# A change to a kernel

A Trainium2 kernel in raw Bass. Each change is traced through the code before it is run; then its result is given, and at the end why.

## The inputs

From the reference program:

~~~python
D_MODEL = 1024
BATCH = 1
SEQ = 1024
DEPTH = 1
GMLP_WIDTH = 512
GMLP_GROUPS = 8
GMLP_HEAD = GMLP_WIDTH // GMLP_GROUPS
CHUNK = 128
S5_WIDTH = 256
S5_GROUP_CH = 16
S5_GROUPS = S5_WIDTH // S5_GROUP_CH
S5_STATE = 64
P_TOTAL = 2 * GMLP_WIDTH + S5_WIDTH + 2 * D_MODEL
N_EXPERTS = 16
CAPACITY_FACTOR = 2
EXPERT_FF = 2048
EPS = 1e-6
HEAD_DIM = 128
HEADS_PER_GROUP = 4
DILATION_GROUPS = ((128, 1), (512, 4), (2048, 16))
N_GROUPS = 3
ATT_WIDTH = HEADS_PER_GROUP * HEAD_DIM
QKV_WIDTH = N_GROUPS * ATT_WIDTH
BAND_BLOCK = 128
LRU_WIDTH = D_MODEL
LRU_BLOCKS = 16
LRU_BLOCK_DIM = LRU_WIDTH // LRU_BLOCKS
CONV_WIDTH = 4
LRU_C = 8.0
N_BRANCHES = 2
NORM_EPS = 1e-6
NEG_INF = -1e30
SPLIT_SIZES = (QKV_WIDTH, QKV_WIDTH, QKV_WIDTH, ATT_WIDTH, LRU_WIDTH, LRU_WIDTH, N_BRANCHES * D_MODEL)
IN_WIDTH = 3 * QKV_WIDTH + ATT_WIDTH + 2 * LRU_WIDTH + N_BRANCHES * D_MODEL
_drawn_inputs = setup_inputs
def setup_inputs(seed=0):
    out = dict(first_inputs(seed))
    for name, value in second_inputs(seed + 1).items():
        if name != "x":
            out[name + "_2"] = value
    return out
def setup_inputs(seed=0):
    import zlib
    import numpy as np
    out = dict(_drawn_inputs(seed))
    spreads = {}
    factors = {'norm1_g': 3.227,
     'b_gate': 8.0,
     'gmlp_ln_g': 6.155,
     'gmlp_ln_b': 5.856,
     's5_lam_re': 200.0,
     's5_lam_im': 24.304,
     's5_log_dt': 79.424,
     's5_b_re': 149.784,
     's5_b_im': 140.304,
     's5_c_re': 172.504,
     's5_c_im': 107.4,
     's5_b_glu': 23.855,
     'norm2_g': 4.029,
     'final_g': 2.755,
     'b_mod_2': 4.299,
     'g_pre_2': 3.155,
     'conv_b_2': 6.723,
     'b_rg_2': 64.0,
     'b_ig_2': 64.0,
     'g_post_2': 11.455}
    for name, (base, spread) in spreads.items():
        noise = np.random.default_rng([zlib.crc32(name.encode()), seed]).standard_normal(out[name].shape)
        drawn = base * np.exp(spread * noise) if base else spread * noise
        out[name] = __import__('jax').numpy.asarray(drawn.astype(out[name].dtype))
    for name, factor in factors.items():
        out[name] = (out[name] * factor).astype(out[name].dtype)
    return out
~~~

## The kernel

This version passes the check below. Parts that the changes do not touch are left out, as marked.

~~~python
from contextlib import ExitStack
import numpy as np
import concourse.bass as bass
from concourse import mybir
F32 = mybir.dt.float32
F32R = mybir.dt.float32r
I32 = mybir.dt.int32
U32 = mybir.dt.uint32
ALU = mybir.AluOpType
ACT = mybir.ActivationFunctionType
AX = mybir.AxisListType
N_TOK = 1024
D = 1024
N_EXPERTS = 16
EPS = 1e-6
# ... lines 16 to 75 left out
    def then_inc(self, sem, by):
        return self
def counted(*args, **kwargs):
    return Counted()
class Engine:
    def __init__(self, signals, real):
        self.s, self.real, self.met, self.end = signals, real, {}, ("", 0)
    def wait_ge(self, sem, value):
        if self.met.get(sem, 0) < value:
            self.met[sem] = value
            if self.real is not None:
                self.real.wait_ge(self.s.handle(sem), value)
    def at(self, *key):
        if self.real is not None and key not in self.s.known:
            raise KeyError(key)
        return self.s.known.get(key, ("", 0))
    def inc(self, name, *key):
        sem = self.s.count(name, 1, (name, *key))
        self.end = self.s.known[(name, *key)]
        return sem, 1
    def dma(self, name, *key):
        sem = self.s.count(name, 16, (name, *key))
        name = self.s.known[(name, *key)][0]
        if name not in self.s.dmas:
            self.s.dmas.append(name)
        return sem, 16
    def mark(self, *key):
        self.s.known[key] = self.end
    def last(self):
        return self.end
    def step(self):
        return self.inc(self.STEP, self.s.values.get(self.STEP, 0))
    def evict(self, b, *key, of=None):
        name = f"bank{b}_free"
        fill = self.at(*of)[1] if of else self.met[f"bank{b}_full"]
        assert (name, fill) not in self.s.emptied, (name, fill, key)
        self.s.emptied.add((name, fill))
        self.s.count(name, 1, (name, self.s.values.get(name, 0)))
        self.end = (name, fill)
        if key:
            self.mark(*key)
        return self.s.handle(name), 1
class TensorEngine(Engine):
# ... lines 119 to 125 left out
    def fill(self, b, *key):
        self.s.fills[b] += 1
        name = f"bank{b}_full"
        self.s.count(name, 1, key)
        self.end = self.s.known[key]
        return self.s.handle(name), 1
# ... lines 132 to 165 left out
class Tiles:
# ... lines 167 to 170 left out
        self.bank = [ctx.enter_context(nc.psum_tensor(f"bank{i}", [128, 512], F32)) for i in range(8)]
# ... lines 172 to 176 left out
    def sb(self, name, word, shape, dt=F32):
        size = 1
# ... lines 179 to 200 left out
        self.r1 = sb("r1", const + 1968, [128, 8])
# ... lines 202 to 233 left out
    def first(self):
# ... lines 235 to 270 left out
        self.rows = self.dram("scr_rows", [1024, 1024])
# ... lines 272 to 296 left out
        self.last = (sb("e_last_h", z + 6144, [128, 1024], F32R), sb("e_last_l", z + 7168, [128, 1024], F32R))
# ... lines 298 to 344 left out
        self.o_w = (sb("o_wh", hid, [128, 8, 1024], F32R), sb("o_wl", hid + 8192, [128, 8, 1024], F32R))
        self.o_s = [(sb(f"o_h{i}", spl + 2048 * i, [128, 8, 128], F32R),
                     sb(f"o_l{i}", spl + 1024 + 2048 * i, [128, 8, 128], F32R)) for i in range(2)]
        self.o_raw = [sb(f"o_raw{i}", y + at, [128, 2048]) for i, at in enumerate((20440, 18392))] + self.b_raw
        self.o_junk = sb("o_junk", spl + 4096, [128, 1024])
        self.o_post = sb("o_post", spl + 5120, [128, 1024])
        self.o_x = [sb(f"o_x{i}", y + 16384 + 1024 * i, [128, 1024]) for i in range(2)]
        self.o_r = [sb(f"o_r{i}", y + 18432 + 1024 * i, [128, 1024]) for i in range(2)]
def shaped(a, k):
    return a.rearrange("p (k n) -> p k n", k=k)
def then(e):
    e.wait_ge(*e.last())
    return e
def three(e, out, a, b, first, last):
    e.matmul(out, a[0], b[0], start=first, stop=False)
    e.matmul(out, a[0], b[1], start=False, stop=False)
    return e.matmul(out, a[1], b[0], start=False, stop=last)
# ... lines 362 to 365 left out
def dve_rsqrt(e, ms, root, inv, tmp, out, ready):
    e.wait_ge(*e.at(*ready))
    e.reciprocal(inv, root).then_inc(*e.step())
    then(e).tensor_tensor(tmp, inv, inv, ALU.mult).then_inc(*e.step())
    then(e).scalar_tensor_tensor(tmp, tmp, -0.5, ms, ALU.mult, ALU.mult).then_inc(*e.step())
    then(e).scalar_tensor_tensor(out, tmp, 1.5, inv, ALU.add, ALU.mult).then_inc(*e.step())
# ... lines 372 to 383 left out
def w_tile(high, low, s, k, size=2048):
    return shaped(high[s][:, 0:size], k), shaped(low[s][:, 0:size], k)
def pe_channels(e, t, b, w, cols, hid, half, n_k, key, ready=None, behind=None):
    tok = slice(512 * half, 512 * half + 512)
    e.wait_ge(*e.free(b))
    for kk in range(n_k):
# ... lines 390 to 397 left out
    for kk in range(n_k):
# ... lines 399 to 403 left out
        for half in range(2):
# ... lines 405 to 445 left out
    e.activation(T(9), T(7), ACT.Sin, scale=0.5).then_inc(*e.step())
    e.activation(T(10), T(1), ACT.Tanh, scale=0.5).then_inc(*e.inc("s5_functions"))
# ... lines 448 to 563 left out
    e.activation(si, ph, ACT.Sin, scale=SIN_TURN).then_inc(*e.step())
    e.activation(ka, ph, ACT.Sin, scale=0.5 * SIN_TURN).then_inc(*e.inc("s5_table", b))
# ... lines 566 to 588 left out
def act_s5_turn(e, t, b):
    for d, bk in ((0, S5_BANKS[0]), (1, S5_BANKS[1])):
# ... lines 591 to 595 left out
        e.activation(t.win[:, d, :, 128:192], src[:, :, 0:64], ACT.Copy,
                     scale=-1.0).then_inc(*e.evict(bk, "s5_win", b, d))
# ... lines 598 to 704 left out
    for kk in range(4):
        turn(0, kk)
    for kk in range(8):
# ... lines 708 to 712 left out
    for kk in range(8):
# ... lines 714 to 719 left out
        ct, ab, half, b = slot // 4, slot // 2 % 2, slot % 2, slot // 8
# ... lines 721 to 751 left out
        for half in range(2):
# ... lines 753 to 790 left out
def act_first(e, t):
# ... lines 792 to 802 left out
    def square(i):
# ... lines 804 to 806 left out
        e.activation(t.a_junk[:, (0, 1, 0, 0, 1, 0)[i], :], t.a_x[:, i, :], ACT.Square,
                     accum_out=st[:, 0, i:i + 1]).then_inc(*e.inc("x_squared", i))
    def root(half):
        cols = slice(4 * half, 4 * half + 4)
# ... lines 811 to 813 left out
        at = slice(1024 * part, 1024 * part + 1024)
        e.wait_ge(*e.at(f"w1_part{part}_in"))
        e.activation(t.a_wh[0][:, at], t.a_raw[0][:, at], ACT.Copy).then_inc(*e.inc("w1_round", 0, part))
    def high(half, kk):
# ... lines 818 to 820 left out
        e.activation(t.a_hid[0][:, kk, 512 * half:512 * half + 512], t.bank[b][:, :], ACT.Identity,
                     scale=p["norm1_g"][:, kk:kk + 1]).then_inc(*e.inc("hid_high", half, kk))
# ... lines 823 to 828 left out
    def scale(i):
# ... lines 830 to 854 left out
    for kk in range(8):
# ... lines 856 to 862 left out
        ct, ab, half, b = slot // 4, slot // 2 % 2, slot % 2, slot // 8
# ... lines 864 to 884 left out
        for half in range(2):
# ... lines 886 to 904 left out
        for half in range(2):
# ... lines 906 to 923 left out
def dve_first(e, t):
# ... lines 925 to 937 left out
        cols = slice(4 * half, 4 * half + 4)
# ... lines 939 to 951 left out
        at = slice(1024 * part, 1024 * part + 1024)
# ... lines 953 to 956 left out
    def low(half, kk):
        b, at = 4 + kk % 4, slice(512 * half, 512 * half + 512)
        e.wait_ge(*e.at("pc_in"))
        e.wait_ge(*e.at("hid_high", half, kk))
        e.scalar_tensor_tensor(t.a_hid[1][:, kk, at], t.bank[b][:, :], p["norm1_g"][:, kk:kk + 1],
                               t.a_hid[0][:, kk, at].bitcast(F32), ALU.mult,
                               ALU.subtract).then_inc(*e.evict(b, "hid_made", half, kk, of=("x_turned", half, kk)))
# ... lines 964 to 1017 left out
    then(e).tensor_scalar(st[:, 2, :], mv[:, :, 1], EPS, None, ALU.add).then_inc(*e.inc("v_mean"))
# ... lines 1019 to 1036 left out
    def turn_br_a(kt):
        for half in range(2):
            b, tok = 4 + (2 * kt + half) % 4, slice(512 * half, 512 * half + 512)
            e.wait_ge(*e.at("ba_high", kt, half))
            e.tensor_tensor(t.ba[1][:, kt, tok], t.bank[b][:, :], t.ba[0][:, kt, tok].bitcast(F32),
                            ALU.subtract).then_inc(*e.evict(b, "ba_made", kt, half, of=("ba_turned", kt, half)))
# ... lines 1043 to 1059 left out
        for half in range(2):
            e.wait_ge(*e.at("glu_made", ct, half))
    e.tensor_tensor(t.y_s[:, :, :], t.y_s[:, :, :], t.y_g[:, :, :], ALU.mult).then_inc(*e.inc("y_gated"))
def sp_first(e, t):
# ... lines 1064 to 1083 left out
    for slot in range(32):
        ct, ab, half, n = slot // 4, slot // 2 % 2, slot % 2, slot % 4
# ... lines 1086 to 1090 left out
        e.dma_start(t.sig1[ct, half, ab], t.a_sig[n][:, :]).then_inc(*e.dma(f"sig_out{n}", "first", slot))
# ... lines 1092 to 1106 left out
def act_round_up(e, t, j):
# ... lines 1108 to 1113 left out
    e.activation(t.a_wh[s][:, 0:1536], t.a_raw[i % 2][:, 0:1536], ACT.Copy).then_inc(*e.inc("w2_round", i))
# ... lines 1115 to 1119 left out
def act_round_out(e, t, j):
# ... lines 1121 to 1123 left out
    e.activation(t.a_wo[0][:, :, 256 * j:256 * j + 256], shaped(t.a_raw[i % 2], 8),
                 ACT.Copy).then_inc(*e.inc("w2_round", i))
def dve_low_out(e, t, j):
    i, cols = W2_OUT[j], slice(256 * j, 256 * j + 256)
# ... lines 1128 to 1131 left out
def pe_out(e, t):
    banks = lambda n, b: 4 * (1 - b) + n % 4
    def branch(n, b):
        ct, half = n // 2, n % 2
        j, bk = ct // 2, banks(n, b)
        wt = w_tile(t.a_wh, t.a_wl, j % 2, 6, 1536)
        cols, tok = slice(128 * (ct % 2), 128 * (ct % 2) + 128), slice(512 * half, 512 * half + 512)
# ... lines 1139 to 1144 left out
        for kk in ks:
            rows = [a[:, kk, tok] for a in t.ba] if b else [a[:, kk - 4, tok] for a in t.bb_]
            m = three(e, t.bank[bk][:, :], [a[:, kk, cols] for a in wt], rows, kk == ks[0], kk == ks[-1])
        m.then_inc(*e.fill(bk, "branch", n, b))
# ... lines 1149 to 1156 left out
    def route(tt):
        s = tt % 2
        for j in range(2):
# ... lines 1160 to 1162 left out
            four_transposes(e, t, b, [t.xg[s][:, 512 * j + 128 * i:512 * j + 128 * i + 128] for i in range(4)]
                            ).then_inc(*e.fill(b, "xg_turned", tt, j))
    def logits(tt):
# ... lines 1166 to 1169 left out
        for kk in range(8):
# ... lines 1171 to 1173 left out
        m.then_inc(*(e.fill(7, "logits", tt) if tt == 7 else e.inc("logits", tt)))
    for tt in range(8):
        s = tt % 2
        for half in range(2):
# ... lines 1178 to 1185 left out
            m.then_inc(*e.fill(b, "out", tt, half))
# ... lines 1187 to 1196 left out
    m.then_inc(*e.fill(4, "scores_turned"))
    for half in range(2):
        e.wait_ge(*e.at("mod_made", 4 + half))
        e.wait_ge(*e.free(half))
        e.matmul(t.bank[half][:, :], t.k["ones"], t.acc[:, 2048 + 512 * half:2560 + 512 * half], start=True,
                 stop=True).then_inc(*e.fill(half, "post_summed", half))
# ... lines 1203 to 1207 left out
    m.then_inc(*e.fill(6, "mod_summed"))
# ... lines 1209 to 1212 left out
    m.then_inc(*e.fill(4, "best_turned"))
# ... lines 1214 to 1219 left out
def act_out(e, t):
    st = t.stat
    def split_merged(tt, k0=0, k1=8):
        if tt < 8:
            s = tt % 2
            merged_after(e, tt, k1)
            e.activation(t.mt[s][0][:, k0:k1, :], t.m_t[:, k0:k1, 128 * tt:128 * tt + 128],
                         ACT.Copy).then_inc(*e.inc("merged_high", tt, k0))
# ... lines 1228 to 1237 left out
    def route(tt):
        s = tt % 2
        for j in range(2):
# ... lines 1241 to 1246 left out
            e.activation(t.h2_t[s][:, 4 * j:4 * j + 4, :], t.bank[b][:, :].rearrange("p (k n) -> p k n", n=128),
                         ACT.Copy).then_inc(*e.evict(b, "h2_made", tt, j))
    for tt in range(8):
# ... lines 1250 to 1252 left out
        col = lambda i: st[:, i, tt:tt + 1]
        e.wait_ge(*e.at("x1_half", tt, 1))
        e.wait_ge(*e.at("branch", 15, 1))
        then(e).activation(t.sq[:, :], t.x_slot[tt % 2][:, :], ACT.Square,
                           accum_out=col(8)).then_inc(*e.inc("x1_squared", tt))
        e.wait_ge(*e.at("x1_mean", tt))
        e.activation(col(10), col(9), ACT.Sqrt).then_inc(*e.inc("x1_root", tt))
    route(7)
    for half in range(2):
        e.wait_ge(*e.at("post_summed", half))
        e.wait_ge(*e.at("merged_split", 7, 7))
        e.activation(t.mod_post[:, 512 * half:512 * half + 512], t.bank[half][:, :],
                     ACT.Copy).then_inc(*e.evict(half, "post_taken", half))
def dve_out(e, t):
# ... lines 1267 to 1277 left out
    for n in range(16):
        s = n % 2
        (ga, gb), (ba, bb) = t.a_gate[s], (n % 4, 4 + n % 4)
        for ab in range(2):
            e.wait_ge(*e.at(f"gate_in{s}{ab}", "first", n))
# ... lines 1283 to 1296 left out
        j, kk = 2 * (i // 16) + i % 2, i // 2 % 8
# ... lines 1298 to 1309 left out
    for tt in range(8):
# ... lines 1311 to 1315 left out
        for half in range(2):
# ... lines 1317 to 1330 left out
        col = lambda i: st[:, i, tt:tt + 1]
        e.wait_ge(*e.at("x1_squared", tt))
        e.tensor_scalar(col(9), col(8), 1.0 / D, EPS, ALU.mult, ALU.add).then_inc(*e.inc("x1_mean", tt))
# ... lines 1334 to 1337 left out
        then(e).tensor_scalar(t.xr[s][:, :], xg[:, :], col(13), None, ALU.mult).then_inc(*e.inc("row_made", tt))
    E, ki, sc, best, at, pick = t.r_tiles, t.r_ki, t.r_sc, t.r_best, t.r_at, t.r_pick
# ... lines 1340 to 1351 left out
    halves = lambda a: a.rearrange("p (h i n) -> p h i n", h=2, n=16)
    for half in range(2):
        then(e).tensor_tensor(E[:, 5, :].rearrange("p (i h n) -> p h i n", h=2, n=16)[:, half, :, :],
                              halves(E[:, 1, :])[:, half, :, :],
# ... lines 1356 to 1399 left out
def sp_out(e, t):
# ... lines 1401 to 1414 left out
    def load_gates(n):
        if n < 16:
# ... lines 1417 to 1421 left out
            for q in range(4):
                e.wait_ge(*e.at(f"sig_out{q}", "first", 28 + q))
            for ab in range(2):
                e.dma_start(t.a_gate[s][ab][:, :], t.sig1[n // 2, n % 2, ab]
                            ).then_inc(*e.dma(f"gate_in{s}{ab}", "first", n))
# ... lines 1427 to 1432 left out
    at = 4
# ... lines 1434 to 1462 left out
    for tt in range(8):
# ... lines 1464 to 1473 left out
        e.dma_start(t.rows[128 * tt:128 * tt + 128, :], t.xr[s][:, :]).then_inc(*e.dma(f"rows_out{s}", tt))
# ... lines 1475 to 1497 left out
def act_round_expert(e, t, i):
    if i < N_E_TILES:
# ... lines 1500 to 1502 left out
        e.activation(t.e_wh[s][:, 0:2048], t.e_raw[slot][:, 0:2048], ACT.Copy).then_inc(*e.inc("e_round", i))
# ... lines 1504 to 1510 left out
def pe_experts(e, t):
    def turn_rows(x):
        for j in range(2):
# ... lines 1514 to 1516 left out
            four_transposes(e, t, b, [t.e_rows[:, 512 * j + 128 * i:512 * j + 128 * i + 128] for i in range(4)]
                            ).then_inc(*e.fill(b, "rows_turned", x, j))
    def up_products(i, bank, x, kh, key):
# ... lines 1520 to 1525 left out
        for j in range(4):
            kk = 4 * kh + j
            m = three(e, t.bank[bank][:, :], [a[:, kk, :] for a in t.e_x], [a[:, j, :] for a in wt], kk == 0, kk == 7)
        m.then_inc(*(e.fill(bank, *key) if kh else e.inc("e_half", i)))
        e.mark("e_spent", i)
    def down_products(i, s, j):
# ... lines 1532 to 1538 left out
        for jj in range(2):
            kk = 2 * j + jj
            for n, (a, q) in enumerate(((t.hh, 0), (t.hh, 1), (t.hl, 0))):
                for half in range(2):
                    m = e.matmul(t.bank[4 + half][:, :], a[h][:, kk, :], wt[q][:, jj, 512 * half:512 * half + 512],
                                 start=(fq == 0 and kk == 0 and n == 0), stop=(fq == 3 and kk == 3 and n == 2))
                    if fq == 3 and kk == 3 and n == 2:
                        m.then_inc(*e.fill(4 + half, "down", s // 4, half))
# ... lines 1547 to 1549 left out
    def turn_hidden(s):
# ... lines 1551 to 1553 left out
        four_transposes(e, t, b, [t.e_hid[h][:, 128 * i:128 * i + 128] for i in range(4)]
                        ).then_inc(*e.fill(b, "hid_turned", s))
# ... lines 1556 to 1573 left out
def act_experts(e, t):
    def turn_rows(x):
        for j in range(2):
# ... lines 1577 to 1579 left out
            e.activation(t.e_x[0][:, 4 * j:4 * j + 4, :], t.bank[6 + j][:, :].rearrange("p (k n) -> p k n", n=128),
                         ACT.Copy).then_inc(*e.inc("e_x_high", x, j))
    def turn_hidden(s):
# ... lines 1583 to 1585 left out
        e.activation(t.hh[h][:, :, :], t.bank[b][:, :].rearrange("p (k n) -> p k n", n=128),
                     ACT.Copy).then_inc(*e.inc("hh_high", s))
# ... lines 1588 to 1590 left out
    for s in range(N_STEPS + 1):
# ... lines 1592 to 1609 left out
        if s:
# ... lines 1611 to 1615 left out
            if s == N_STEPS:
                for half in range(2):
                    e.wait_ge(*e.at("down", done, half))
                    e.activation(t.last[0][:, 512 * half:512 * half + 512], t.bank[4 + half][:, :], ACT.Identity,
                                 scale=t.gate[:, done:done + 1]).then_inc(*e.inc("last_high", half))
            elif (s - 1) % 4 == 3:
                for half in range(2):
# ... lines 1623 to 1625 left out
                    e.activation(t.e_y[:, 512 * half:512 * half + 512], t.bank[4 + half][:, :], ACT.Identity,
                                 scale=t.gate[:, done:done + 1]).then_inc(*e.evict(4 + half, "y_made", done, half))
def dve_experts(e, t):
    def turn_rows(x):
        for j in range(2):
            e.wait_ge(*e.at("e_x_high", x, j))
            e.tensor_tensor(t.e_x[1][:, 4 * j:4 * j + 4, :], t.bank[6 + j][:, :].rearrange("p (k n) -> p k n", n=128),
                            t.e_x[0][:, 4 * j:4 * j + 4, :].bitcast(F32),
                            ALU.subtract).then_inc(*e.evict(6 + j, "e_x", x, j, of=("rows_turned", x, j)))
    def turn_hidden(s):
        h, b = s % 2, 6 + s % 2
        e.wait_ge(*e.at("hh_high", s))
        e.tensor_tensor(t.hl[h][:, :, :], t.bank[b][:, :].rearrange("p (k n) -> p k n", n=128),
                        t.hh[h][:, :, :].bitcast(F32),
                        ALU.subtract).then_inc(*e.evict(b, "h_made", s, of=("hid_turned", s)))
    turn_rows(0)
    for s in range(N_STEPS + 1):
# ... lines 1643 to 1662 left out
        if s:
# ... lines 1664 to 1667 left out
            if s == N_STEPS:
                done = N_EXPERTS - 1
                for half in range(2):
                    cols = slice(512 * half, 512 * half + 512)
                    e.wait_ge(*e.at("last_high", half))
                    e.scalar_tensor_tensor(t.last[1][:, cols], t.bank[4 + half][:, :], t.gate[:, done:done + 1],
                                           t.last[0][:, cols].bitcast(F32), ALU.mult,
                                           ALU.subtract).then_inc(*e.evict(4 + half, "last_made", half,
                                                                      of=("down", done, half)))
def dve_last_rows(e, t):
    at = t.stat[:, 0:2, :]
# ... lines 1679 to 1687 left out
def pool_experts(e, t):
    def gather(x):
        if x < N_EXPERTS:
# ... lines 1691 to 1697 left out
            e.indirect_dma_start(t.e_rows[:, :], None, t.rows,
# ... lines 1699 to 1739 left out
def act_round_w(e, t, i):
# ... lines 1741 to 1750 left out
    e.activation(t.b_wh[s][:, 0:2048], t.b_raw[s][:, 0:2048], ACT.Copy).then_inc(*e.inc("w_round", i))
# ... lines 1752 to 1775 left out
def pe_turn_second(e, t, half, kk):
# ... lines 1777 to 1780 left out
    four_transposes(e, t, b, [t.b_s[4 * half + j][:, 128 * kk:128 * kk + 128] for j in range(4)]
                    ).then_inc(*e.fill(b, "b_turned", half, kk))
# ... lines 1783 to 1787 left out
def act_turn_second(e, t, half, behind):
    cols = slice(512 * half, 512 * half + 512)
    for kk in range(9):
        if kk < 8 and kk % 2 == 0:
# ... lines 1792 to 1794 left out
            e.activation(t.b_tmp[kk % 3][:, :], t.bank[b][:, :], ACT.Identity, scale=t.scale2[:, kk:kk + 1],
                         bias=t.shift2[:, kk:kk + 1]).then_inc(*e.evict(b, "b_shifted", half, kk))
        if kk > 0:
            e.wait_ge(*e.at("b_shifted", half, kk - 1))
            e.activation(t.b_hid[0][:, kk - 1, cols], t.b_tmp[(kk - 1) % 3][:, :],
                         ACT.Copy).then_inc(*e.inc("b_high", half, kk - 1))
        behind(kk)
def dve_turn_second(e, t, half, behind):
    cols = slice(512 * half, 512 * half + 512)
    for kk in range(10):
# ... lines 1805 to 1816 left out
def pe_place(e, t, i, part):
    e.wait_ge(*e.at("places_made"))
    for half in range(2):
        b, cols = PLACE_BANKS[i][half], slice(512 * half, 512 * half + 512)
# ... lines 1821 to 1825 left out
        m = e.matmul(t.bank[b][:, :], t.places[:, i, :], t.last[part][:, cols], start=part == 0, stop=part == 1)
        if part:
            m.then_inc(*e.fill(b, "placed", i, half))
def dve_add_placed(e, t, i):
    x = t.b_x1[i]
    for half in range(2):
        b, cols = PLACE_BANKS[i][half], slice(512 * half, 512 * half + 512)
# ... lines 1833 to 1843 left out
def act_square_rows(e, t, i, which):
# ... lines 1845 to 1853 left out
    e.activation(out[:, :], (t.b_x1, t.b_t)[which][i][:, :], ACT.Square,
                 accum_out=t.stat[:, which, i:i + 1]).then_inc(*e.inc("b_squared", i, which))
def act_scale_root(e, t, half):
    cols = slice(4 * half, 4 * half + 4)
    e.wait_ge(*e.at("b_mean", half))
    e.activation(t.stat[:, 4, cols], t.stat[:, 3, cols], ACT.Sqrt).then_inc(*e.inc("b_root", half))
def dve_scale(e, t, half):
    cols = slice(4 * half, 4 * half + 4)
    at = lambda n: t.stat[:, n, cols]
    e.wait_ge(*e.at("b_squared", 4 * half + 3, 0))
    e.wait_ge(*e.at("b_squared", 4 * half + 3, 1))
    e.tensor_scalar(at(2), at(0), 1.0 / D, EPS, ALU.mult, ALU.add).then_inc(*e.step())
    e.tensor_scalar(at(3), at(1), 1.0 / D, None, ALU.mult).then_inc(*e.step())
    then(e).scalar_tensor_tensor(at(3), at(2), EPS, at(3), ALU.mult, ALU.add).then_inc(*e.inc("b_mean", half))
    dve_rsqrt(e, *(at(n) for n in range(3, 8)), ("b_root", half))
# ... lines 1869 to 1873 left out
def act_scale(e, t, half):
    e.wait_ge(*e.at("b_rsqrt", half))
    for i in range(4 * half + 2, 4 * half + 4):
        e.activation(t.b_s[i][:, :], t.b_t[i][:, :], ACT.Copy, scale=t.stat[:, 7, i:i + 1]).then_inc(*e.step())
    e.mark("b_scaled_act", half)
def attention_units():
# ... lines 1880 to 1885 left out
        at = len(units)
# ... lines 1887 to 1895 left out
    return [(u, behind.get(i, [])) for i, u in enumerate(units)]
# ... lines 1897 to 1914 left out
def pe_second(e, t):
# ... lines 1916 to 1921 left out
    for kk in range(4):
        pe_turn_second(e, t, 0, kk)
    def first_head(half, behind):
# ... lines 1925 to 1928 left out
        for kk in range(8):
            e.wait_ge(*e.at("b_hid", half, kk))
            for which in range(2):
                m = three(e, t.bank[2 * which + half][:, :], [a[:, kk, 128 * which:128 * which + 128] for a in wt],
                          [a[:, kk, 512 * half:512 * half + 512] for a in t.b_hid], kk == 0, kk == 7)
                if kk == 7:
                    m.then_inc(*e.fill(2 * which + half, "qk", 0, which, half))
# ... lines 1936 to 1939 left out
        for i, at in ((5, 3), (6, 7), (7, 7)):
# ... lines 1941 to 1950 left out
    def scores(n):
# ... lines 1952 to 1954 left out
        for i in range(8):
            b, col, lo = 4 + i // 2, 256 * (i % 2), 0 if (i, 0) in blocks else 128
            ks = slice(128 * i - 128 + lo, 128 * i + 128)
            e.wait_ge(*e.at("qk_made", n, 1, 1))
            e.wait_ge(*e.free(b))
            m = three(e, t.bank[b][:, col + lo:col + 256], [x[:, 128 * i:128 * i + 128] for x in q],
                      [x[:, ks] for x in k], True, True)
            if i % 2:
                m.then_inc(*e.fill(b, "scores", n, i // 2))
    def turn(n, part):
        blocks = part_blocks(n, part)
        if blocks:
# ... lines 1967 to 1969 left out
            four_transposes(e, t, b, [t.t_s[:, q, 128 * j:128 * j + 128] for q, j in blocks]
                            ).then_inc(*e.fill(b, "p_turned", n, part))
    def turn_values(n):
        for j, b in enumerate(value_banks(n)[1]):
# ... lines 1974 to 1976 left out
            four_transposes(e, t, b, [t.t_vt[:, 128 * i:128 * i + 128] for i in range(4 * j, 4 * j + 4)]
                            ).then_inc(*e.fill(b, "v_turned", n, j))
    def read(n, half):
        blocks, k = blocks_of(n // 4), 2 * (n % 2)
        for q in range(4 * half, 4 * half + 4):
# ... lines 1982 to 1992 left out
            if q % 2:
                m.then_inc(*e.fill(b, "o_read", n, q // 2))
    for u, steps in attention_units():
        tile, first, last = unit_tile(u)
# ... lines 1997 to 2001 left out
        elif u[0] == "qk":
            n, half, which = u[1:]
            pe_channels(e, t, 2 * which + half, wt, slice(128 * which, 128 * which + 128), t.b_hid, half, 8,
                        ("qk", n, which, half), ("b_hid", half))
        elif u[0] == "values":
            n, half = u[1:]
            pe_channels(e, t, value_banks(n)[0][half], wt, slice(128 * (n % 2), 128 * (n % 2) + 128), t.b_hid, half, 8,
                        ("v", n, half), behind=behind_values if u == ("values", 1, 0) else None)
        else:
            j, half = u[1:]
            pe_channels(e, t, 2 * (j % 2) + half, wt, slice(128 * (j % 2), 128 * (j % 2) + 128), t.b_hid, half, 8,
                        ("ag", j, half))
        if last:
            e.mark("w_spent", tile)
        for step in steps:
# ... lines 2017 to 2025 left out
def act_second(e, t):
# ... lines 2027 to 2031 left out
        if kk in (5, 6):
# ... lines 2033 to 2038 left out
    def exps(n):
        blocks = blocks_of(n // 4)
        a, nm = t.t_a[2 * (n % 2):2 * (n % 2) + 2], t.t_nm[:, n % 2, :]
        for h in range(2):
            e.wait_ge(*e.at("maxima", n, h))
            for q in range(4 * h, 4 * h + 4):
                lo = 0 if (q, 0) in blocks else 128
                e.activation(t.t_s[:, q, lo:256], t.t_s[:, q, lo:256], ACT.Exp, scale=ATT_SCALE, bias=nm[:, q:q + 1],
                             accum_out=a[h][:, q % 4, 129:130]).then_inc(*e.step())
            e.mark("exps", n, h)
    def turn(n, part):
        blocks = part_blocks(n, part)
        if blocks:
# ... lines 2052 to 2054 left out
            e.activation(t.t_p[part][0][:, 0:len(blocks), :],
                         t.bank[4 + part][:, 0:128 * len(blocks)].rearrange("p (t n) -> p t n", n=128),
                         ACT.Copy).then_inc(*e.inc("p_high", n, part))
    def turn_values(n):
        for j, b in enumerate(value_banks(n)[1]):
# ... lines 2060 to 2062 left out
            e.activation(value_part(t, n, j, 0), t.bank[b][:, :].rearrange("p (t n) -> p t n", n=128),
                         ACT.Copy).then_inc(*e.inc("v_high", n, j))
    def read(n, half):
        k = 2 * (n % 2) + half
        for j in range(2):
# ... lines 2068 to 2071 left out
            e.activation(t.t_a[k][:, 2 * j:2 * j + 2, 0:128], read_bank(t, b)[:, :, 0, :],
                         ACT.Copy).then_inc(*e.step())
            e.mark("a_begun", n, 2 * half + j)
    def values(n, half):
# ... lines 2076 to 2079 left out
        e.activation(half_of(t.t_vt, r, half), t.bank[b][:, :].rearrange("p (l r) -> p r l", r=r),
                     ACT.Copy).then_inc(*e.evict(b, "vt_made", n, half))
    for u, steps in attention_units():
        tile, first, last = unit_tile(u)
# ... lines 2084 to 2095 left out
        if first and tile:
            act_round_w(e, t, tile + 1)
        if u[0] == "qk":
            n, half, which = u[1:]
            r = STRIDE[n // 4]
            size = 512 // r
# ... lines 2102 to 2104 left out
            e.activation(qk_part(t, n, which, half, 0), t.bank[2 * which + half][:, :].rearrange(
                "p (l r) -> p r l", r=r), ACT.Copy).then_inc(*e.inc("qk_high", n, which, half))
# ... lines 2107 to 2117 left out
        for step in steps:
# ... lines 2119 to 2130 left out
def half_of(tile, r, half):
    size = 512 // r
    return tile[:, :].rearrange("p (r l) -> p r l", r=r)[:, :, size * half:size * half + size]
# ... lines 2134 to 2139 left out
def dve_second(e, t):
# ... lines 2141 to 2155 left out
    def maxima(n):
# ... lines 2157 to 2159 left out
        for i in range(1, 8, 2):
# ... lines 2161 to 2166 left out
            for q in (i - 1, i):
                col, lo = 256 * (q % 2), 0 if (q, 0) in blocks else 128
                mask = t.k["pair"] if g == 2 else t.k["band"][:, lo:256]
                m = e.tensor_tensor_reduce(t.t_s[:, q, lo:256], t.bank[b][:, col + lo:col + 256], mask, 1.0, -3.0e38,
# ... lines 2171 to 2177 left out
    def turn(n, part):
        blocks = part_blocks(n, part)
        if blocks:
            high, low = (x[:, 0:len(blocks), :] for x in t.t_p[part])
            e.wait_ge(*e.at("p_high", n, part))
            e.tensor_tensor(low, t.bank[4 + part][:, 0:128 * len(blocks)].rearrange("p (t n) -> p t n", n=128),
                            high.bitcast(F32), ALU.subtract).then_inc(*e.evict(4 + part, "p_made", n, part,
                                                                             of=("p_turned", n, part)))
    def turn_values(n):
        for j, b in enumerate(value_banks(n)[1]):
            e.wait_ge(*e.at("v_high", n, j))
            e.tensor_tensor(value_part(t, n, j, 1), t.bank[b][:, :].rearrange("p (t n) -> p t n", n=128),
                            value_part(t, n, j, 0).bitcast(F32),
                            ALU.subtract).then_inc(*e.evict(b, "v_made", n, j, of=("v_turned", n, j)))
    def read(n, half):
        k = 2 * (n % 2) + half
        for j in range(2):
# ... lines 2195 to 2197 left out
            e.tensor_tensor(out, read_bank(t, b)[:, :, 1, :], out, ALU.add).then_inc(
                *e.evict(b, "a_made", n, 2 * half + j, of=("o_read", n, 2 * half + j)))
    for u, steps in attention_units():
        tile, first, last = unit_tile(u)
        if u == ("qk", 0, 0, 0):
            e.wait_ge(*e.at("b_t_out0", 3))
        if u == ("values", 0, 0):
# ... lines 2205 to 2213 left out
            dve_rsqrt(e, st[:, 2, :], st[:, 3, :], st[:, 4, :], st[:, 5, :], t.r1[:, :], ("r1_root",))
# ... lines 2215 to 2218 left out
        if first and tile:
            dve_low_w(e, t, tile + 1)
        if u[0] == "qk":
# ... lines 2222 to 2224 left out
            e.tensor_tensor(qk_part(t, n, which, half, 1), t.bank[b][:, :].rearrange("p (l r) -> p r l", r=r),
                            qk_part(t, n, which, half, 0).bitcast(F32),
                            ALU.subtract).then_inc(*e.evict(b, "qk_made", n, which, half, of=("qk", n, which, half)))
        for step in steps:
# ... lines 2229 to 2237 left out
def sp_second(e, t):
# ... lines 2239 to 2255 left out
    for u, steps in attention_units():
        tile, first, last = unit_tile(u)
        if u == ("qk", 0, 1, 0):
            sp_load_w(e, t, 2)
        if first and tile:
# ... lines 2261 to 2266 left out
        for step in steps:
# ... lines 2268 to 2288 left out
    for engine in ("pe", "act", "dve"):
# ... lines 2290 to 2295 left out
        for half in range(2):
# ... lines 2297 to 2302 left out
def pe_lru_gates(e, t, ct):
    for half in range(2):
        tok = slice(512 * half, 512 * half + 512)
# ... lines 2306 to 2308 left out
        for n, (w, x) in enumerate(((0, 0), (0, 1), (1, 0))):
            for k in range(2):
                b, rows = 4 + 2 * half + k, slice(64 * k, 64 * k + 64)
                m = e.matmul(t.bank[b][:, :], t.l_wgs[w][rows, :], t.l_cvs[x][rows, tok], start=n == 0, stop=n == 2)
                if n == 2:
                    m.then_inc(*e.fill(b, "lru_gate", ct, half, k))
def act_lru_gates(e, t, ct):
    rt, it, at, tt = t.l_t
    if ct:
        e.wait_ge(*e.at("lru_made", ct - 1))
    for half in range(2):
        for k in range(2):
            b, tok = 4 + 2 * half + k, slice(512 * half, 512 * half + 512)
            own, other = slice(64 * k, 64 * k + 64), slice(64 - 64 * k, 128 - 64 * k)
# ... lines 2323 to 2329 left out
    then(e).activation(at[:, :], rt[:, :], ACT.Exp, scale=t.decay[:, ct:ct + 1]).then_inc(*e.inc("lru_a", ct))
    e.wait_ge(*e.at("lru_a", ct))
    e.activation(rt[:, :], rt[:, :], ACT.Tanh, scale=t.decay[:, ct:ct + 1]).then_inc(*e.inc("lru_th", ct))
    e.activation(tt[:, :], at[:, :], ACT.Square).then_inc(*e.inc("lru_sq", ct))
    e.wait_ge(*e.at("lru_q", ct))
    e.activation(tt[:, :], tt[:, :], ACT.Sqrt, scale=-1.0, bias=t.k["tiny"]).then_inc(*e.inc("lru_root", ct))
def dve_lru_gates(e, t, ct):
    rt, it, at, tt = t.l_t
# ... lines 2338 to 2350 left out
def pe_lru(e, t):
    for ct in range(8):
# ... lines 2353 to 2355 left out
        for which in range(2):
            for half in range(2):
                pe_channels(e, t, 2 * which + half, wt, slice(128 * which, 128 * which + 128), t.b_hid, half, 8,
# ... lines 2359 to 2364 left out
    for slot in range(32):
        ct, which, half, b = slot // 4, slot // 2 % 2, slot % 2, slot % 4
        tile = 28 + ct
        e.wait_ge(*e.at("w_split", tile))
        pe_channels(e, t, b, w_tile(t.b_wh, t.b_wl, tile % 2, 8), slice(128 * which, 128 * which + 128), t.b_hid,
# ... lines 2370 to 2374 left out
        if slot in turns:
# ... lines 2376 to 2379 left out
            four_transposes(e, t, b, [t.mix[:, j, :] for j in range(4)]).then_inc(*e.fill(b, "mix_turned", i))
def act_lru(e, t):
    p = t.p
    for ct in range(8):
        tile, s = 20 + ct, ct % 2
        act_round_w(e, t, tile + 1)
        for which in range(2):
            for half in range(2):
# ... lines 2388 to 2390 left out
                if which == 0:
                    if ct >= 2:
                        e.wait_ge(*e.at("conv_made", ct - 2))
                    e.activation(t.l_u[s][:, 3 + 512 * half:515 + 512 * half], t.bank[b][:, :],
                                 ACT.Copy).then_inc(*e.evict(b, "u_made", ct, half))
# ... lines 2396 to 2400 left out
                if which == 0 and half == 1:
                    if ct >= 2:
                        e.wait_ge(*e.at("lru_iu", ct - 2))
                    then(e).activation(t.l_cv[s][:, :], t.l_u[s][:, 3:1027], ACT.Identity,
                                       scale=p["conv_w"][:, ct:ct + 1],
# ... lines 2406 to 2412 left out
        e.activation(t.l_cvs[0][:, :], t.l_cv[s][:, :], ACT.Copy).then_inc(*e.inc("cv_high", ct))
        e.wait_ge(*e.at(f"l_wg_in{s}", ct))
        e.activation(t.l_wgs[0][:, :], t.l_wg[s][:, :], ACT.Copy).then_inc(*e.inc("wg_high", ct))
    mixes, turns = mix_slots()
    for slot in range(32):
# ... lines 2418 to 2426 left out
        if slot in turns:
            i = turns[slot]
            e.wait_ge(*e.at("gated2", i))
            e.activation(t.m_ba[0][:, :, 128 * i:128 * i + 128], t.g_in[i % 2][:, :, :],
                         ACT.Copy).then_inc(*e.inc("m_ba_high", i))
        if slot in mixes:
            i = mixes[slot]
            e.wait_ge(*e.at("mix_top", i))
            e.activation(t.sm[:, 1, :, :], t.sm[:, 1, :, :], ACT.Exp, scale=ATT_SCALE).then_inc(*e.inc("mix_exp", i))
        if slot == 30:
            act_round_pab(e, t, 0)
def dve_lru(e, t):
# ... lines 2439 to 2455 left out
    for slot in range(32):
# ... lines 2457 to 2460 left out
        if slot in turns:
            i = turns[slot]
            b, tok, g = 4 + i % 4, slice(128 * i, 128 * i + 128), t.g_in[i % 2]
# ... lines 2464 to 2509 left out
def sp_lru(e, t):
# ... lines 2511 to 2517 left out
    def load_heads(i):
        if i < 8:
            rows = slice(128 * i, 128 * i + 128)
# ... lines 2521 to 2523 left out
            e.dma_start(t.a_in[:, :, :], t.scr_heads[rows]).then_inc(*e.dma("a_in", i))
            if i >= 2:
                e.wait_ge(*e.at("m_ba", i - 2))
            e.dma_start(t.g_in[i % 2][:, :, :], t.scr_g[:, :, rows].rearrange("k p n -> p k n")
# ... lines 2528 to 2535 left out
        ct, which, half, n = slot // 4, slot // 2 % 2, slot % 2, slot % 4
# ... lines 2537 to 2553 left out
def act_round_pab(e, t, i):
# ... lines 2555 to 2557 left out
    e.activation(t.b_wh[s][:, 0:1536], t.b_raw[s][:, 0:1536], ACT.Copy).then_inc(*e.inc("pab_round", i))
# ... lines 2559 to 2565 left out
        e.wait_ge(*e.at("m_ba", 7))
    else:
        e.wait_ge(*e.at("pab_split", 4 + j))
    e.dma_start(t.o_raw[j][:, :], t.ins["w_o"][j]).then_inc(*e.dma(f"raw{j}_in", "wo", j))
def act_round_wo(e, t, j, free):
    e.wait_ge(*e.at(f"raw{j}_in", "wo", j))
    e.wait_ge(*e.at(*free))
    e.activation(t.o_w[0][:, :, 256 * j:256 * j + 256], shaped(t.o_raw[j], 8),
                 ACT.Copy).then_inc(*e.inc("wo_round", j))
def dve_low_wo(e, t, j):
    cols = slice(256 * j, 256 * j + 256)
# ... lines 2577 to 2585 stand in the diff
        wt = w_tile(t.b_wh, t.b_wl, tile % 2, 12, 1536)
        rows = t.p_l if which else t.m_ba
        tok, size = slice(512 * half, 512 * half + 512), 8 if which else 4
        e.wait_ge(*e.at("pab_split", tile))
        e.wait_ge(*e.free(bk))
        e.wait_ge(*e.at("m_ba", 7))
        for kk in range(size):
            if which:
                e.wait_ge(*e.at("p_l", kk))
            m = three(e, t.bank[bk][:, :], [a[:, 4 * which + kk, :] for a in wt], [a[:, kk, tok] for a in rows],
                      kk == 0, kk == size - 1)
        m.then_inc(*e.fill(bk, "up2", n, which))
    for n in range(4):
        branch(n, 0)
    for n in range(16):
        if n >= 4:
            branch(n, 0)
        branch(n, 1)
        if n % 2:
# ... lines 2605 to 2620 stand in the diff
        e.wait_ge(*e.at("lru_made", 7))
        e.activation(t.p_l[0][:, kk, :], t.lru[:, kk, :], ACT.Copy).then_inc(*e.inc("p_lh", kk))
        if kk == 1:
            act_round_pab(e, t, 1)
    def split_out(i):
        if i < 8:
            e.wait_ge(*e.at("o_made", 14 + i // 4))
            if i >= 2:
                e.wait_ge(*e.at("out2", i - 2, 1))
            e.activation(t.o_s[i % 2][0][:, :, :], t.p_o[:, :, 128 * i:128 * i + 128],
                         ACT.Copy).then_inc(*e.inc("o_high", i))
    for n in range(16):
        if n % 2 and n // 2 + 2 < 8:
            act_round_pab(e, t, n // 2 + 2)
        if n == 14:
            split_out(0)
            act_round_wo(e, t, 0, ("up2", 14, 1))
            act_round_wo(e, t, 1, ("up2", 14, 1))
    for j in (2, 3):
        act_round_wo(e, t, j, ("up2", 15, 1))
    st = t.stat
# ... lines 2642 to 2653 stand in the diff
    for kk in range(8):
        e.wait_ge(*e.at("p_lh", kk))
        e.tensor_tensor(t.p_l[1][:, kk, :], t.lru[:, kk, :], t.p_l[0][:, kk, :].bitcast(F32),
                        ALU.subtract).then_inc(*e.inc("p_l", kk))
        if kk == 1:
            dve_low_pab(e, t, 1)
    def split_out(i):
        if i < 8:
            e.wait_ge(*e.at("o_high", i))
            e.wait_ge(*e.at("o_made", 14 + i // 4))
            high, low = t.o_s[i % 2]
# ... lines 2665 to 2677 left out
                              ALU.add).then_inc(*e.inc("o_made", n))
        if n % 2 and ct + 2 < 8:
            dve_low_pab(e, t, ct + 2)
        if n == 14:
            split_out(0)
            dve_low_wo(e, t, 0)
            dve_low_wo(e, t, 1)
    for j in (2, 3):
        dve_low_wo(e, t, j)
    st = t.stat
    for i in range(8):
# ... lines 2689 to 2708 stand in the diff
        if n < 16:
            s = n % 2
            e.wait_ge(*e.at("merge", 31))
            if n < 2:
                e.wait_ge(*e.at("w_spent", 34 + s))
            else:
                e.wait_ge(*e.at("o_made", n - 2))
            for q in range(4):
                e.wait_ge(*e.at(f"m_sig_out{q}", 28 + q))
            for ab in range(2):
                e.dma_start(t.p_gate[s][ab][:, :], t.sig2[n // 2, n % 2, ab]
# ... lines 2720 to 2725 left out
        if n % 2 and n // 2 + 4 < 8:
            sp_load_pab(e, t, n // 2 + 4)
        if n == 11:
            for j in range(4):
                sp_load_wo(e, t, j)
    def load_x(i):
        if i < 8:
            s = i % 2
            e.wait_ge(*e.at("up2", 15, 1))
            e.wait_ge(*e.at("o_made", 15))
# ... lines 2736 to 2742 stand in the diff
    e.wait_ge(*e.at("post_out"))
# ... lines 2744 to 2751 stand in the diff
def tensor_program(e, t):
    pe_first(e, t)
    pe_out(e, t)
    pe_experts(e, t)
    pe_second(e, t)
    pe_lru(e, t)
    pe_up(e, t)
def scalar_program(e, t):
    act_first(e, t)
    act_out(e, t)
# ... lines 2762 to 2788 left out
        for engine, run in ((TensorEngine, tensor_program), (ScalarEngine, scalar_program),
                            (VectorEngine, vector_program), (PoolEngine, pool_program),
                            (SyncEngine, sync_program)):
# ... lines 2792 to 2826 left out
def _tiles(w, cols, n_k):
    w = np.asarray(w).reshape(n_k, 128, -1)
    out = np.empty((len(cols), 128, n_k, len(cols[0])), np.float32)
    for i, cc in enumerate(cols):
# ... lines 2831 to 2852 left out
    cols = [ar(1024, 1280)]
# ... lines 2854 to 2881 left out
    cols = []
# ... lines 2883 to 2899 left out
def kernel(**inputs):
# ... lines 2901 to 2907 left out
    out = nc.dram_tensor("out_0_dram", (1, N_TOK, D), F32, kind="ExternalOutput").ap()
# ... lines 2909 to 2911 left out
~~~

## The check

Each version is built for the chip and then run in the instruction-level simulator with its race detector on. The run must end, and the outputs must be finite and agree with the reference within bounds. A version can fail by a data race, a semaphore race, a deadlock, NaN or inf, wrong values, a read of memory that it has not written, or a refusal by the build. The simulator fills memory that was never written with NaN and refuses most reads of bytes that still belong to an earlier tile. The race detector takes semaphore waits and drains, with what follows from them, as order. Queue order serves between TensorE's matmuls and transposes, except in the row-tile case below; on another engine it does not order a compute instruction's write after an earlier compute instruction's read, whatever the distance. It also counts as data races, when nothing orders them, two engines on one PSUM bank and 32-partition quadrant, reads included; two matmuls from different row tiles of one tiling mode into one bank and quadrant; and two Pool instructions in which different Q7 cores both read or both write the same 16 partitions, the cores being counted from each operand's start partition. A wait on an engine's compute instruction covers its earlier compute instructions. Most reads of SBUF or PSUM bytes last written under another tensor's name are refused, padding included.

## Change 1, to the kernel above

~~~diff
--- before.py
+++ after.py
@@ -2577,9 +2577,10 @@
     e.wait_ge(*e.at("wo_round", j))
     e.tensor_tensor(t.o_w[1][:, :, cols], shaped(t.o_raw[j], 8), t.o_w[0][:, :, cols].bitcast(F32),
                     ALU.subtract).then_inc(*e.inc("wo_split", j))
-def out_parts(i):
-    size = 256 if i == 0 else 512
-    return size, [(2 * (i % 2) + j * size // 512, size * j) for j in range(1024 // size)]
+def out_pieces(i):
+    if i == 7:
+        return [(2, 0, 512), (3, 512, 256), (0, 768, 256)]
+    return [(2 * (i % 2) + half, 512 * half, 512) for half in range(2)]
 def pe_up(e, t):
     def branch(n, which):
         half, bk, tile = n % 2, 4 * which + n % 4, n // 2
@@ -2605,16 +2606,17 @@
             e.mark("pab_spent", n // 2)
     for i in range(8):
         s = i % 2
-        size, parts = out_parts(i)
-        for b, at in parts:
+        for n, (b, first, size) in enumerate(out_pieces(i)):
             e.wait_ge(*e.at("o_split", i))
             e.wait_ge(*e.free(b))
-            e.wait_ge(*e.at("wo_split", min(3, (at + size - 1) // 256)))
-            for kk in range(8):
-                m = three(e, t.bank[b][:, at % 512:at % 512 + size], [a[:, kk, :] for a in t.o_s[s]],
-                          [a[:, kk, at:at + size] for a in t.o_w], kk == 0, kk == 7)
-            if (at + size) % 512 == 0:
-                m.then_inc(*e.fill(b, "out2", i, at // 512))
+            width = 512 if i else 256
+            for at in range(first, first + size, width):
+                width = min(width, first + size - at)
+                e.wait_ge(*e.at("wo_split", min(3, (at + width - 1) // 256)))
+                for kk in range(8):
+                    m = three(e, t.bank[b][:, at - first:at - first + width], [a[:, kk, :] for a in t.o_s[s]],
+                              [a[:, kk, at:at + width] for a in t.o_w], kk == 0, kk == 7)
+            m.then_inc(*e.fill(b, "out2", i, n))
 def act_up(e, t):
     for kk in range(8):
         e.wait_ge(*e.at("merge", 31))
@@ -2642,12 +2644,16 @@
     for i in range(8):
         split_out(i + 1)
         col = lambda n: st[:, n, i:i + 1]
-        for half in range(2):
-            e.wait_ge(*e.at("out2", i, half))
+        for n, (b, first, size) in enumerate(out_pieces(i)):
+            e.wait_ge(*e.at("out2", i, n))
             e.wait_ge(*e.at("o_made", 14))
             e.wait_ge(*e.at("o_made", 15))
-            then(e).activation(t.o_junk[:, 512 * half:512 * half + 512], t.bank[2 * (i % 2) + half][:, :], ACT.Square,
-                               accum_out=col(half)).then_inc(*e.inc("o_squared", i, half))
+            then(e).activation(t.o_junk[:, first:first + size], t.bank[b][:, 0:size], ACT.Square,
+                               accum_out=col((0, 1, 8)[n])).then_inc(*e.inc("o_squared", i, n))
+            if n == 0:
+                e.wait_ge(*e.at(f"o_x_in{i % 2}", i))
+                e.activation(t.o_x[i % 2][:, :], t.o_x[i % 2][:, :], ACT.Copy,
+                             scale=t.r1[:, i:i + 1]).then_inc(*e.inc("o_x_scaled", i))
         e.wait_ge(*e.at("o_mean", i))
         e.activation(col(4), col(3), ACT.Sqrt).then_inc(*e.inc("o_root", i))
 def dve_up(e, t):
@@ -2689,20 +2695,35 @@
         split_out(i + 1)
         s = i % 2
         col = lambda n: st[:, n, i:i + 1]
-        e.wait_ge(*e.at("o_squared", i, 1))
-        e.tensor_tensor(col(2), col(0), col(1), ALU.add).then_inc(*e.step())
-        then(e).tensor_scalar(col(3), col(2), 1.0 / D, EPS, ALU.mult, ALU.add).then_inc(*e.inc("o_mean", i))
-        dve_rsqrt(e, *(col(n) for n in range(3, 8)), ("o_root", i))
-        then(e).wait_ge(*e.at("post_in"))
+        pieces = out_pieces(i)
+        def weighted(n):
+            b, first, size = pieces[n]
+            cols = slice(first, first + size)
+            e.wait_ge(*e.at("o_squared", i, n))
+            e.tensor_tensor(t.o_r[s][:, cols], t.bank[b][:, 0:size], t.o_post[:, cols],
+                            ALU.mult).then_inc(*e.evict(b, "o_weighted", i, n, of=("out2", i, n)))
+        e.wait_ge(*e.at("post_in"))
         if i >= 2:
             e.wait_ge(*e.at(f"out_stored{s}", i - 2))
+        weighted(0)
+        if i == 7:
+            weighted(1)
+            e.tensor_tensor(col(0), col(0), col(1), ALU.add).then_inc(*e.step())
+            then(e)
+        last = len(pieces) - 1
+        e.wait_ge(*e.at("o_squared", i, last))
+        e.tensor_tensor(col(2), col(0), col((0, 1, 8)[last]), ALU.add).then_inc(*e.step())
+        then(e).tensor_scalar(col(3), col(2), 1.0 / D, EPS, ALU.mult, ALU.add).then_inc(*e.inc("o_mean", i))
+        weighted(last)
+        dve_rsqrt(e, *(col(n) for n in range(3, 8)), ("o_root", i))
+        then(e)
+        for n in range(last + 1):
+            e.wait_ge(*e.at("o_weighted", i, n))
+        e.wait_ge(*e.at("o_x_scaled", i))
         for half in range(2):
             cols = slice(512 * half, 512 * half + 512)
-            e.scalar_tensor_tensor(t.o_r[s][:, cols], t.bank[2 * s + half][:, :], col(7), t.o_post[:, cols], ALU.mult,
-                                   ALU.mult).then_inc(*e.evict(2 * s + half, of=("out2", i, half)))
-        e.wait_ge(*e.at(f"o_x_in{s}", i))
-        then(e).scalar_tensor_tensor(t.o_r[s][:, :], t.o_x[s][:, :], t.r1[:, i:i + 1], t.o_r[s][:, :], ALU.mult,
-                                     ALU.add).then_inc(*e.inc("result", i))
+            e.scalar_tensor_tensor(t.o_r[s][:, cols], t.o_r[s][:, cols], col(7), t.o_x[s][:, cols], ALU.mult,
+                                   ALU.add).then_inc(*e.inc("result", i, half))
 def sp_up(e, t):
     ins = t.ins
     def load_gates(n):
@@ -2736,7 +2757,7 @@
             e.wait_ge(*e.at("b_t_out0", 3))
             e.wait_ge(*e.at("b_t_out1", 7))
             if i >= 2:
-                e.wait_ge(*e.at("result", i - 2))
+                e.wait_ge(*e.at("result", i - 2, 1))
             e.dma_start(t.o_x[s][:, :], t.scr_t[128 * i:128 * i + 128, :]).then_inc(*e.dma(f"o_x_in{s}", i))
     load_x(0)
     load_x(1)
@@ -2744,8 +2765,13 @@
     e.dma_start(t.o_post[:, :], t.scr_post).then_inc(*e.dma("post_in"))
     for i in range(8):
         s = i % 2
-        e.wait_ge(*e.at("result", i))
-        e.dma_start(t.out[0, 128 * i:128 * i + 128, :], t.o_r[s][:, :]).then_inc(*e.dma(f"out_stored{s}", i))
+        rows = slice(128 * i, 128 * i + 128)
+        e.wait_ge(*e.at("result", i, 0))
+        if i == 7:
+            e.dma_start(t.out[0, rows, 0:512], t.o_r[s][:, 0:512]).then_inc(*e.dma("out_begun"))
+        e.wait_ge(*e.at("result", i, 1))
+        cols = slice(512 if i == 7 else 0, 1024)
+        e.dma_start(t.out[0, rows, cols], t.o_r[s][:, cols]).then_inc(*e.dma(f"out_stored{s}", i))
         load_x(i + 2)
     for name in list(e.s.dmas):
         e.wait_ge(name, e.s.values[name])
~~~

### Trace

1. The hunks in order.
- `out_parts` becomes `out_pieces`: tile 7 gives (bank 2, 0, 512), (bank 3, 512, 256), (bank 0, 768, 256); other tiles give banks `2*(i%2)+half`, 512 wide.
- `pe_up`: one `free(b)` wait and one `fill(b, "out2", i, n)` per piece, with an inner loop over `width`.
- `act_up`: squares per piece into `o_junk`, accumulators `col(0)`, `col(1)`, `col(8)`; a new in-place Copy of `o_x[i%2]` scaled by `r1`, signal `o_x_scaled`.
- `dve_up`: `weighted(n)` writes `o_r[s]` from the bank and evicts it; a partial sum for tile 7; `result` is signalled per half.
- `load_x`: waits on `("result", i-2, 1)`.
- Store loop: tile 7 leaves in two DMAs, `out_begun` and `out_stored1`.

2. TensorE indices. Tile 0, piece 0: `width` 256, `at` 0 and 256, bank 0 columns 0:256 and 256:512, waits `wo_split` 0 and 1. Piece 1: `at` 512 and 768, bank 1, waits 2 and 3. Tile 3: one pass per piece, banks 2 and 3, 512 wide. Tile 7, piece 1: `range(512, 768, 512)` yields 512 only, `width = min(512, 256)` = 256, bank 3 columns 0:256, weights 512:768. `width` is reset for piece 2: `at` 768, bank 0 columns 0:256, weights 768:1024. All 1024 columns are covered.
Does tile 0's second group spoil the first in the shared bank? The Trainium skill, "PSUM — Partial Sum Buffer", states that a first matmul clears the written-bits and keeps the data, and that matmuls complete in program order. The first group has ended its eight `kk` before the second starts, so columns 0:256 stay intact.

3. Fills against evictions. Bank 0 is filled for tiles 0, 2, 4, 6 and for tile 7 piece 2. `weighted` runs for n = 0 and `last` = 1 on tiles 0 to 6, and for 0, 1 and `last` = 2 on tile 7. Each fill gets one `evict(..., of=("out2", i, n))`, so the `emptied` assertion sees no repeat. The body of `free` is left out. Tile 7 piece 2 needs bank 0 from `weighted(0)` of tile 6, which needs only `o_squared` (6, 0) and `out_stored0` of tile 4.

4. Two engines on one bank? `weighted(n)` waits `o_squared` (i, n), so the ScalarE read of bank b has completed. While VectorE reads piece 0's bank, ScalarE reads piece 1's, a different one. On tile 7 the banks are 2, 3, 0, all distinct. The eviction by VectorE therefore covers both readers before TensorE refills.

5. `o_s` reuse. `split_out(i)` on ScalarE still waits `("out2", i-2, 1)`. The largest call is i = 7, needing (5, 1), which is the last piece of tile 5. The third piece of tile 7 has no later writer of `o_s[1]`.

6. The new Copy on ScalarE. Writer of `o_x[s]`: the DMA, met by `wait_ge(o_x_in{s}, i)`. Reader: the final VectorE op, after `wait_ge("o_x_scaled", i)`. Next load: waits `("result", i-2, 1)`, a VectorE instruction that covers result 0, and which followed `o_x_scaled` (i-2). The scale is a `[128, 1]` fp32 SBUF slice, the form `act_scale` also uses, and legal as a pointer scale.
Is `r1` ordered before a ScalarE read? VectorE writes it in `dve_second` through `dve_rsqrt(..., t.r1[:, :], ("r1_root",))`. ScalarE has waited on `o_made` 14 and 15, later VectorE instructions, and a wait covers the earlier ones.
Neighbours on ScalarE: the next `then(e)` waits on `e.last()`, now `o_x_scaled`, which covers the square of piece 0 as well.

7. Accumulators. ScalarE writes `st[:, 0|1|8, i]`. Is index 8 in bounds and free? `act_out` writes `col(8)` of `t.stat` and `dve_out` reads `col(13)`, so the row exists if the tile is the same; the shape line is left out. The earlier reader of row 8 is `x1_mean` on VectorE, covered by the `o_made` waits. The column is written by `accum_out` before VectorE reads it at `wait_ge("o_squared", 7, 2)`.
Tile 7 sum: `weighted(1)` has waited (7, 1), so `col(0) += col(1)` reads finished values. `then(e)` waits that step, then `col(2) = col(0) + col(8)`. The three partial sums cover 512 + 256 + 256 columns. Tiles 0 to 6: `col(2) = col(0) + col(1)` after waits on (i, 0) and (i, 1).

8. VectorE chain. `then(e).tensor_scalar(col(3), ...)` waits the add. `weighted(last)` touches only `o_r`. `dve_rsqrt` waits `o_root`, which followed `o_mean`, so its read of `col(3)` is ordered. `then(e)` closes `col(7)`.
The waits on `o_weighted`: `evict` sets `self.end = (name, fill)` and marks the key, with `fill` the count of `bank{b}_full`. By step 3 each fill in this loop has one eviction, so `bank{b}_free` reaches `fill` at exactly this instruction, given equal counts on entry, which keys such as `qk_made` already need for their waits. The read of `o_r` after its write is ordered.
Write of `o_r[s]` after the store of tile i-2: `out_stored{s}` is waited before `weighted(0)`; the store itself followed result (i-2, 1). For tiles 0 and 1, `post_in` follows `load_x(0)` on SyncE, which waited `up2` (15, 1) and `o_made` 15, and `weighted(0)` follows `o_squared`, hence `out2`, hence `wo_split` 1 or later; `dve_low_wo` 2 and 3 are covered through the `then(e)` waits and, for tile 0, lie on other `o_raw` tiles (`b_raw`). `o_raw[0]` at y+20440 and `o_raw[1]` at y+18392 are read by splits 0 and 1, which piece 0 of tile 0 waited on.
Operands: one PSUM input and one SBUF input in `weighted`; two SBUF inputs from partition 0 plus a pointer scalar in the final op. Both are legal.

9. Values. Before: x·r1 + bank·col7·post. After: (bank·post)·col7 + (x·r1). Only the rounding order differs.

10. A cycle of waits? ScalarE at tile i waits `o_x_in` i after the first square. The load needs result (i-2, 1), and SyncE issues it after the store of tile i-2; neither needs the products of tile i. For tiles 0 and 1 the loads need `up2` 15, `o_made` 15 and the `b_t_out` stores. VectorE at tile i runs `split_out(i+1)`, needing `o_high` (i+1), issued before ScalarE's waits of tile i. `post_in` is now waited earlier; SyncE issues it after `post_out`, with no dependence on results. `weighted(last)` sits between `o_mean` and the `o_root` wait and blocks on a value already met.

11. Stores. Tiles 0 to 6 store 0:1024 after both results. Tile 7 stores 0:512 after result (7, 0), while VectorE writes columns 512:1024, disjoint bytes; the second DMA writes 512:1024 of the output. `out_begun` is a new name, incremented once by 16, and `dma` appends it to `e.s.dmas`, which the final loop waits on. The semaphore total cannot be formed from the printed lines; the change adds two names, `o_x_scaled` and `out_begun`.

12. Weighing. No fault follows from the printed lines. The riskiest new accesses are the in-place ScalarE scaling of `o_x`, closed by `wait_ge(o_x_in...)`, `wait_ge("o_x_scaled", i)` and `("result", i-2, 1)`, and the reuse of bank 0 by tile 7, closed by `e.wait_ge(*e.free(b))` against the eviction in `weighted(0)` of tile 6. The forecast is that this version passes.

Verdict before the run: it passes the check (chance of passing: 85 in 100).

### Result

The version passed the check. It also gave the right result on a Trainium2 chip.

## Why change 1 passed

A near version failed with a data race:

~~~text
PsumBankConflict: PSUM bank conflict (core 0): DVE READ(bank0) and the earlier Activation READ(bank0) both use PSUM bank 0, partitions 0-31, and nothing orders them: the earlier instruction is Activation instruction #1369 and engine DVE is only synchronized with Activation instructions through #1368.
Prior Instruction I-18142 : ACT Activation wait:S[high]>=291 out=[dt.float32@o_junk_295_set:[[1024, 128], [1, 512]], dt.float32@stat_51_set:[[128, 128], [1, 1]]] in=[dt.float32@bank0_set:[[512, 128], [1, 512]], 0, 1, 0] func=ActivationFunctionType.Square  update:S[squared]++1
[cut]
~~~

From that version to this one (the hunks that bear on the fault; 3 others are left out):

~~~diff
--- before.py
+++ after.py
@@ -2643,11 +2645,11 @@
         split_out(i + 1)
         col = lambda n: st[:, n, i:i + 1]
-        for half in range(2):
-            e.wait_ge(*e.at("out2", i, half))
+        for n, (b, first, size) in enumerate(out_pieces(i)):
+            e.wait_ge(*e.at("out2", i, n))
             e.wait_ge(*e.at("o_made", 14))
             e.wait_ge(*e.at("o_made", 15))
-            then(e).activation(t.o_junk[:, 512 * half:512 * half + 512], t.bank[2 * (i % 2) + half][:, :], ACT.Square,
-                               accum_out=col(half)).then_inc(*e.inc("o_squared", i, half))
-            if half == 0:
+            then(e).activation(t.o_junk[:, first:first + size], t.bank[b][:, 0:size], ACT.Square,
+                               accum_out=col((0, 1, 8)[n])).then_inc(*e.inc("o_squared", i, n))
+            if n == 0:
                 e.wait_ge(*e.at(f"o_x_in{i % 2}", i))
                 e.activation(t.o_x[i % 2][:, :], t.o_x[i % 2][:, :], ACT.Copy,
@@ -2694,21 +2696,33 @@
         s = i % 2
         col = lambda n: st[:, n, i:i + 1]
-        halves = [slice(512 * half, 512 * half + 512) for half in range(2)]
+        pieces = out_pieces(i)
+        def weighted(n):
+            b, first, size = pieces[n]
+            cols = slice(first, first + size)
+            e.wait_ge(*e.at("o_squared", i, n))
+            e.tensor_tensor(t.o_r[s][:, cols], t.bank[b][:, 0:size], t.o_post[:, cols],
+                            ALU.mult).then_inc(*e.evict(b, "o_weighted", i, n, of=("out2", i, n)))
         e.wait_ge(*e.at("post_in"))
         if i >= 2:
             e.wait_ge(*e.at(f"out_stored{s}", i - 2))
-        for half, cols in enumerate(halves):
-            e.wait_ge(*e.at("out2", i, half))
-            e.tensor_tensor(t.o_r[s][:, cols], t.bank[2 * s + half][:, :], t.o_post[:, cols],
-                            ALU.mult).then_inc(*e.step())
-        e.wait_ge(*e.at("o_squared", i, 0))
-        e.wait_ge(*e.at("o_squared", i, 1))
-        e.tensor_tensor(col(2), col(0), col(1), ALU.add).then_inc(*e.step())
+        weighted(0)
+        if i == 7:
+            weighted(1)
+            e.tensor_tensor(col(0), col(0), col(1), ALU.add).then_inc(*e.step())
+            then(e)
+        last = len(pieces) - 1
+        e.wait_ge(*e.at("o_squared", i, last))
+        e.tensor_tensor(col(2), col(0), col((0, 1, 8)[last]), ALU.add).then_inc(*e.step())
         then(e).tensor_scalar(col(3), col(2), 1.0 / D, EPS, ALU.mult, ALU.add).then_inc(*e.inc("o_mean", i))
+        weighted(last)
         dve_rsqrt(e, *(col(n) for n in range(3, 8)), ("o_root", i))
-        then(e).wait_ge(*e.at("o_x_scaled", i))
-        for half, cols in enumerate(halves):
+        then(e)
+        for n in range(last + 1):
+            e.wait_ge(*e.at("o_weighted", i, n))
+        e.wait_ge(*e.at("o_x_scaled", i))
+        for half in range(2):
+            cols = slice(512 * half, 512 * half + 512)
             e.scalar_tensor_tensor(t.o_r[s][:, cols], t.o_r[s][:, cols], col(7), t.o_x[s][:, cols], ALU.mult,
-                                   ALU.add).then_inc(*e.evict(2 * s + half, "result", i, half, of=("out2", i, half)))
+                                   ALU.add).then_inc(*e.inc("result", i, half))
 def sp_up(e, t):
     ins = t.ins
~~~

The easiest place to break was the earlier VectorE read of the output banks. In the starting kernel that read came after `e.wait_ge(*e.at("o_squared", i, 1))`, which covered both squares. The change moves it into `weighted(n)`, whose line `e.wait_ge(*e.at("o_squared", i, n))` holds it until ScalarE's Square of that bank has completed. Each piece of a tile has its own bank (2, 3, 0 on tile 7), so the next Square reads another bank.

Before its `tensor_tensor` from the bank, the near version waited on `post_in`, on the store of tile i-2 and on `e.wait_ge(*e.at("out2", i, half))`, but not on that bank's Square; its `o_squared` waits came after the read. ScalarE waits on the same fill, so both readers were released together. The message names this pair: "DVE READ(bank0) and the earlier Activation READ(bank0)", the earlier one a Square into `o_junk`, instruction #1369, with DVE synchronized only through #1368. The tile is not named; tile 0 is likely.

The deciding rule is that two engines may not touch one bank and quadrant unordered, reads included. The check states it, and the Trainium skill, "PSUM — Partial Sum Buffer", agrees: such reads, when they happen at once, raise a collision error and mostly return wrong data. The near version on a chip: not run.

The trace in hindsight. Step 4 decided it: `weighted(n)` waits on `o_squared` (i, n) before the read, where the near version waited on it only after the read. Two clauses are false. Step 8 says `weighted(last)` "touches only `o_r`"; it writes only `o_r`, but also reads `t.bank[b]` and `t.o_post` and increments the bank's free semaphore. The finding survives, since no `col` column is involved. Step 3 says that `weighted(0)` of tile 6 "needs only" `o_squared` (6, 0) and `out_stored0` of tile 4; it also waits on `post_in` and follows `split_out(7)` on VectorE. That finding survives too, since neither waits on the products of tile 7. Steps resting on left-out lines: 3 (body of `free`), 7 (shape of `t.stat`), 8 (equal fill and evict counts on entry, placement of `b_raw`), 10 (`post_out` and the `b_t_out` stores), 11 (semaphore total). The pass settles these for the check. Step 12 ranked `o_x` and bank 0 reuse as riskiest, above the two-reader conflict.

To carry over. When a change moves a VectorE read of a PSUM bank earlier and ScalarE also reads that bank, check that the moved read is still ordered after the ScalarE instruction, for example by a wait on it or on a later ScalarE compute instruction. A shared wait on the TensorE fill does not order the two readers.
